# A change to a kernel

A Trainium2 kernel in Tile for eight cores. Each change is traced through the code before it is run; then its result is given, and at the end why.

## The inputs

From the reference program:

~~~python
D_MODEL = 1024
BATCH = 1
SEQ = 512
DEPTH = 2
CHUNK = 64
N_MIXERS = 2
EPS = 1e-6
A_HEADS = 16
A_HEAD_DIM = 64
A_KV_HEADS = 2
A_GROUP = A_HEADS // A_KV_HEADS
A_WINDOW = 128
A_WINDOW_CHUNKS = A_WINDOW // CHUNK
ROPE_THETA = 500000.0
ROPE_DIM = A_HEAD_DIM // 4
A_Q_COLS = A_HEADS * A_HEAD_DIM
A_KV_COLS = A_KV_HEADS * A_HEAD_DIM
A_IN_COLS = A_Q_COLS + 2 * A_KV_COLS
R_HEADS = 4
R_QK_DIM = D_MODEL // R_HEADS
R_V_DIM = 2 * D_MODEL // R_HEADS
R_ROT_BASE = 10000.0
R_QK_COLS = R_HEADS * R_QK_DIM
R_V_COLS = R_HEADS * R_V_DIM
R_IN_COLS = 2 * R_QK_COLS + 2 * R_V_COLS
D_FF = 2816
CONV_WIDTH = 3
N_A_LAYERS = (DEPTH + 1) // 2
N_B_LAYERS = DEPTH // 2
kernel_name = "hybrid_swa_sink_retention_convffn"
_drawn_inputs = setup_float32
def setup_float32(seed: int = 0) -> dict:
    key = jax.random.key(0)
    ks = jax.random.split(key, 14)
    f32 = jnp.float32
    def w(k, shape, fan_in):
        return jax.random.normal(k, shape, f32) * (fan_in ** -0.5)
    return {
        "x": jax.random.normal(ks[0], (BATCH, SEQ, D_MODEL), f32),
        "norm1_g": 1.0 + 0.02 * jax.random.normal(ks[1], (DEPTH, D_MODEL), f32),
        "norm2_g": 1.0 + 0.02 * jax.random.normal(ks[2], (DEPTH, D_MODEL), f32),
        "attn_w_qkv": w(ks[3], (N_A_LAYERS, D_MODEL, A_IN_COLS), D_MODEL),
        "attn_w_o": w(ks[4], (N_A_LAYERS, A_Q_COLS, D_MODEL), A_Q_COLS),
        "attn_q_gain": 1.0 + 0.02 * jax.random.normal(ks[5], (N_A_LAYERS, A_HEAD_DIM), f32),
        "attn_k_gain": 1.0 + 0.02 * jax.random.normal(ks[6], (N_A_LAYERS, A_HEAD_DIM), f32),
        "attn_sinks": 0.5 * jax.random.normal(ks[7], (N_A_LAYERS, A_HEADS), f32),
        "ret_w_in": w(ks[8], (N_B_LAYERS, D_MODEL, R_IN_COLS), D_MODEL),
        "ret_w_o": w(ks[9], (N_B_LAYERS, R_V_COLS, D_MODEL), R_V_COLS),
        "ffn_w_up": w(ks[10], (DEPTH, D_MODEL, 2 * D_FF), D_MODEL),
        "ffn_conv_w": w(ks[11], (DEPTH, CONV_WIDTH, 1, 2 * D_FF), CONV_WIDTH),
        "ffn_conv_b": 0.01 * jax.random.normal(ks[12], (DEPTH, 2 * D_FF), f32),
        "ffn_w_down": w(ks[13], (DEPTH, D_FF, D_MODEL), D_FF),
    }
def setup_float32(seed=0):
    import zlib
    import numpy as np
    out = dict(_drawn_inputs(seed))
    spreads = {}
    factors = {'attn_q_gain': 8.0,
     'attn_k_gain': 8.0,
     'attn_sinks': 8.0,
     'ffn_conv_b': 4.667,
     'norm2_g': 2.923}
    for name, (base, spread) in spreads.items():
        noise = np.random.default_rng([zlib.crc32(name.encode()), seed]).standard_normal(out[name].shape)
        drawn = base * np.exp(spread * noise) if base else spread * noise
        out[name] = __import__('jax').numpy.asarray(drawn.astype(out[name].dtype))
    for name, factor in factors.items():
        out[name] = (out[name] * factor).astype(out[name].dtype)
    return out
def setup_inputs():
    return {k: jnp.asarray(v).astype(jnp.bfloat16) for k, v in setup_float32(0).items()}
~~~

## The kernel

This version passes the check below. Parts that the changes do not touch are left out, as marked.

~~~python
import math
import numpy as np
import concourse.bass as bass
from concourse import mybir
BF = mybir.dt.bfloat16
F32 = mybir.dt.float32
F16 = mybir.dt.float16
ALU = mybir.AluOpType
AF = mybir.ActivationFunctionType
AX = mybir.AxisListType
P = 128
T = 512
D = 1024
NH = 2
TH = T // NH
KT = D // P
EPS = 1e-6
C = 8
FF = 2816
FS = FF // C
MP = [128, 128, 96]
SL = [8, 8, 6]
ALL = ("core_a", "core_b", "hbm")
def input_shard_spec():
    return {
        "attn_w_o": (None, None, ALL),
        "ret_w_o": (None, None, ALL),
        "ffn_w_down": (None, None, ALL),
    }
def _host_tables():
    import ml_dtypes
    f = np.float32
    bf = ml_dtypes.bfloat16
    pos = np.arange(T, dtype=f)
    inv = np.power(f(500000.0), -np.arange(8, dtype=f) * f(2.0) / f(16.0)).astype(f)
    ang = pos[:, None] * inv[None, :]
    ca, sa = np.cos(ang).astype(f), np.sin(ang).astype(f)
    arot = np.concatenate([ca, ca, -sa, sa], axis=1)
    arot = arot.reshape(4, P, 32).transpose(1, 0, 2).reshape(P, 128)
    inv = np.power(f(10000.0), -np.arange(128, dtype=f) * f(2.0) / f(256.0)).astype(f)
    ang = inv[:, None] * pos[None, :]
    rc, rs = np.cos(ang), np.sin(ang)
    ident = np.eye(P, dtype=f)
    pairs = np.zeros((P, 4), f)
    for r in range(C):
        pairs[r, r // 2] = 1
    cb = np.concatenate([ident, np.ones((P, P), f), pairs], axis=1).astype(bf)
    rr = np.concatenate([rc, rs], axis=1).astype(bf)
    lg = np.log1p(-np.power(f(2.0), f(-5.0) - np.arange(4, dtype=f))).astype(f)
    s = np.arange(P)[:, None]
    t = np.arange(T)[None, :]
    ok = (s // 64) <= (t // 64)
    dec = np.where(ok[None], np.exp(lg[:, None, None] * np.abs(t - s)[None].astype(f)), 0.0) / 16.0
    return arot.astype(f), cb, rr, dec.astype(f)
def kernel(tc, ins, outs):
    nc = tc.nc
    out = outs[0]
    x = ins["x"]
    arot_np, cb_np, rr_np, dec_np = _host_tables()
    arot_d = nc.inline_tensor(arot_np, name="arot_tab")
    cb_d = nc.inline_tensor(cb_np, name="cb_tab")
    rr_d = nc.inline_tensor(rr_np, name="rr_tab")
    dec_d = nc.inline_tensor(dec_np, name="dec_tab")
    sp, ac = nc.sync, nc.scalar
    V, A, PE, G = nc.vector, nc.scalar, nc.tensor, nc.gpsimd
    pid_s = sp.partition_id()
    pid_a = ac.partition_id()
    from contextlib import ExitStack
    es = ExitStack()
    with es:
        ET = mybir.EngineType
        es.enter_context(tc.manual_schedule(engines={ET.PE, ET.DVE, ET.Activation, ET.Pool}))
        cp = es.enter_context(tc.sbuf_pool(name="cp", bufs=1))
        wk = es.enter_context(tc.sbuf_pool(name="wk", bufs=2))
        early_cm = tc.sbuf_pool(name="early", bufs=1)
        ea = early_cm.__enter__()
        pm = es.enter_context(tc.psum_pool(name="pm", bufs=5))
        pst = es.enter_context(tc.psum_pool(name="pst", bufs=2))
        pw = es.enter_context(tc.psum_pool(name="pw", bufs=1))
        def ct(name, shape, dt=BF, tag=None):
            return cp.tile(shape, dt, name=name, tag=tag or name)
        def et(name, shape, dt=BF, bufs=2):
            return ea.tile(shape, dt, name=name, tag=name, bufs=bufs)
        def mm(o, l, r, st, sp_):
            PE.matmul(o, l, r, start=st, stop=sp_)
        wz = ct("wz", [P, 512])
        V.memset(wz[:], 0.0)
        wps = pw.tile([P, 512], F32, name="warm")
        def warm(n, w=512):
            ps = wps
            for _ in range(n):
                mm(ps[:, 0:w], wz[:, 0:P], wz[:, 0:w], True, True)
        xt = [et(f"xt{i}", [P, D], bufs=1) for i in range(4)]
        wq = et("wq", [P, KT, 256], bufs=1)
        wo = ct("wo", [P, KT, P])
        cb = ct("cb", [P, 260])
        arot = ct("arot", [P, 4, 32], F32)
        rr = ct("rr", [P, 2, T])
        dec = ct("dec", [P, T], F32)
        xown = ct("xown", [P, 4, P])
        wup = [[ct(f"wup0{ab}", [P, KT, FS]) for ab in range(2)], None]
        wdn = [ct("wdn0", [P, 22, P]), None]
        wri = [ct(f"wri{n}", [P, KT, 256]) for n in range(4)]
        wro = ct("wro", [P, 16, P])
        grow = ct("grow", [11, P])
        crow = ct("crow", [16, FS])
        Gt = ct("Gt", [P, 2, 16])
        gcr = ct("gcr", [P, 2])
        gcol = ct("gcol", [P, 2], F32)
        grot = ct("grot", [P, 2, 32], F32)
        arg = ct("arg", [P, 4, 2, 32], F32)
        sk = ct("sk", [P, 2])
        ident = cb[:, 0:128]
        ones = cb[:, 128:256]
        pairs = cb[0:8, 256:260]
        sp.dma_start(out=cb[:], in_=cb_d[:, :])
        for i in range(2):
            sp.dma_start(out=xt[i][:], in_=x[0, i * P:(i + 1) * P, :])
        wqd = ins["attn_w_qkv"]
        kv_a = pid_a // 4
        ac.dma_start(out=wq[:, :, 0:128], in_=wqd[0, :, bass.ds(pid_a * 128, 128)].rearrange("(k p) c -> p k c", p=P))
        ac.dma_start(out=wq[:, :, 128:192], in_=wqd[0, :, bass.ds(kv_a * 64 + 1024, 64)].rearrange("(k p) c -> p k c", p=P))
        ac.dma_start(out=wq[:, :, 192:256], in_=wqd[0, :, bass.ds(kv_a * 64 + 1152, 64)].rearrange("(k p) c -> p k c", p=P))
        sp.dma_start(out=grow[0:8, :], in_=ins["norm1_g"][0, :].rearrange("(k c) -> k c", c=P))
        for i in range(2, 4):
            sp.dma_start(out=xt[i][:], in_=x[0, i * P:(i + 1) * P, :])
        for a, nm_ in enumerate(("attn_q_gain", "attn_k_gain")):
            sp.dma_start(out=Gt[:, a, :], in_=ins[nm_][0:1, 0:16].broadcast_to([P, 16]))
            for b in range(2):
                sp.dma_start(out=gcr[b * 64:b * 64 + 64, a:a + 1], in_=ins[nm_][0:1, :].rearrange("o c -> c o"))
        sp.dma_start(out=arot[:], in_=arot_d[:, :].rearrange("p (t c) -> p t c", c=32))
        sp.dma_start(out=sk[:], in_=ins["attn_sinks"][0:1, bass.ds(pid_s * 2, 2)].broadcast_to([P, 2]))
        sp.dma_start(out=wo[:], in_=ins["attn_w_o"][0].rearrange("(p k) c -> p k c", p=P))
        sp.dma_start(out=xown[:], in_=x[0, :, bass.ds(pid_s * 128, 128)].rearrange("(t p) c -> p t c", p=P))
        sp.dma_start(out=grow[8:9, :], in_=ins["norm2_g"][0:1, bass.ds(pid_s * 128, 128)])
        sp.dma_start(out=grow[9:10, :], in_=ins["norm1_g"][1:2, bass.ds(pid_s * 128, 128)])
        sp.dma_start(out=grow[10:11, :], in_=ins["norm2_g"][1:2, bass.ds(pid_s * 128, 128)])
        def load_up(l):
            for ab in range(2):
                sp.dma_start(out=wup[l][ab][:],
                             in_=ins["ffn_w_up"][l, :, bass.ds(pid_s * FS + ab * FF, FS)].rearrange("(k p) c -> p k c", p=P))
        def load_down(l):
            src = ins["ffn_w_down"][l].rearrange("(r q) c -> r q c", r=C)
            for j in range(3):
                sp.dma_start(out=wdn[l][:, 8 * j:8 * j + SL[j], :],
                             in_=src[:, j * P:j * P + MP[j], :].rearrange("r (p a) c -> r p a c", p=16))
        wrd = ins["ret_w_in"]
        hd_s = pid_s // 2
        def gate(dst, src):
            G.tensor_copy(dst, src)
        def load_ri(n, src=None):
            if src is not None:
                gate(wri[n][0:1, 0, 0:1], src)
            off = [hd_s * 256, hd_s * 256 + 1024, pid_s * 256 + 2048, pid_s * 256 + 4096][n]
            sp.dma_start(out=wri[n][:], in_=wrd[0, :, bass.ds(off, 256)].rearrange("(k p) c -> p k c", p=P))
        def load_rd(src):
            gate(rr[0:1, 0, 0:1], src)
            gate(dec[0:1, 0:1], src)
            sp.dma_start(out=rr[:], in_=rr_d[:, :].rearrange("p (a t) -> p a t", a=2))
            sp.dma_start(out=dec[:], in_=dec_d[bass.ds(hd_s, 1), :, :].rearrange("o p t -> (o p) t"))
        def load_ro(src):
            gate(wro[0:1, 0, 0:1], src)
            sp.dma_start(out=wro[:], in_=ins["ret_w_o"][0].rearrange("(k p) c -> p k c", p=P))
        load_up(0)
        load_ri(1)
        load_ri(0)
        for l in range(2):
            for ab in range(2):
                r0 = l * 8 + ab * 4
                sp.dma_start(out=crow[r0:r0 + 3, :], in_=ins["ffn_conv_w"][l, :, 0, bass.ds(pid_s * FS + ab * FF, FS)])
                sp.dma_start(out=crow[r0 + 3:r0 + 4, :], in_=ins["ffn_conv_b"][l:l + 1, bass.ds(pid_s * FS + ab * FF, FS)])
        load_down(0)
        warm(11)
        tg = pm.tile([P, 16], BF, name="mm")
        PE.transpose(tg[:, 0:8], grow[0:8, :], ident[0:8, 0:8])
        gc1 = ct("gc1", [P, 8], F32)
        V.tensor_copy(gc1[:], tg[:, 0:8])
        nsk = ct("nsk", [P, 2], F32)
        skf = ct("skf", [P, 2], F32)
# ... lines 180 to 183 left out
        V.memset(mexp[:, 1, :], -1.0)
        mexp8 = ct("mexp8", [P, 8], F32)
        V.memset(mexp8[:], -0.5)
        epsD = ct("epsD", [P, 2], F32)
        V.memset(epsD[:, 0:1], D * EPS)
        V.memset(epsD[:, 1:2], 512 * EPS)
        dgt = ct("dg", [P, 3, 3, P])
        dg = [dgt, dgt]
        wqs = et("wqs", [P, KT, 256], F16, bufs=1)
        id16 = ct("id16", [P, P], F16)
        go = ct("go", [P, NH, KT, TH])
        gx = [ct("gx0", [P, NH, C, TH]), ct("gx1", [P, NH, C, TH]), None]
        gst = [ct(f"gst{i}", [C, NH, TH]) for i in range(4)]
        gh = [ct("gh0", [P, NH, 22, TH], tag="gh"), None]
# ... lines 198 to 201 left out
        def open_cc(shared, n):
            nonlocal cc
            cm = tc.collective(replica_groups=groups, shared_outs=shared, sems=n)
            cc = cm.__enter__()
            sems[:] = list(cc.sems)
            return cm
        cm1 = open_cc([go[:], gx[0][:], gx[1][:], gst[0][:], gst[1][:], gh[0][:]], 16)
        def send(dst, src, pat, **kw):
            s = sems.pop(0)
            inc = cc.remote_dma_broadcast_einops(dst, src, remote_sem=s, repeat=pat, **kw)
            return s, inc, dst
        def recv(tok):
            s, inc, dst = tok
            cc.wait_inc(s, inc, acquire=[dst])
        xT = et("xT", [P, KT, T], bufs=1)
        qkT = et("qkT", [P, 2, T], F16, bufs=1)
        Vo = et("Vo", [P, 4, 64], bufs=1)
        Ve = et("Ve", [P, 5, 64], bufs=1)
        V.memset(Ve[:, 0, :], 0.0)
        x1 = ct("x1", [P, T], F32, tag="x1")
# ... lines 222 to 226 left out
        vr = ct("vr", [P, 4, 256])
        g32 = ct("g32", [P, 3], F32)
        cw = ct("cw", [P, 3, 16], F32)
        ss = et("ss", [P, 4], F32, 1)
        rsv = et("rsv", [P, 4], F32, 1)
# ... lines 232 to 234 left out
        pqs, trs = {}, {}
        def x_sq(tt):
            junk = et("junk", [P, D], BF, 1)
            A.activation(junk[:], xt[tt][:], AF.Square, accum_out=ss[:, tt:tt + 1])
        def x_tr(tt):
            tr = pm.tile([P, KT, P], BF, name="mm")
            for k in range(KT):
                PE.transpose(tr[:, k, :], xt[tt][:, k * P:(k + 1) * P], ident)
            trs[tt] = tr
        def x_ev(tt, eng):
            (A.copy if eng is A else V.tensor_copy)(xT[:, :, tt * P:(tt + 1) * P], trs[tt][:])
        def x_st(tt):
            G.tensor_scalar(sqs[tt][:, :, 64:65], ss[:, tt:tt + 1].unsqueeze(1).broadcast_to([P, 3, 1]), 64 * EPS / D, 64 * EPS * EPS, ALU.mult, ALU.add)
            G.tensor_scalar(rsv[:, tt:tt + 1], ss[:, tt:tt + 1], 1.0 / D, EPS, ALU.mult, ALU.add)
            G.tensor_tensor(rsv[:, tt:tt + 1], rsv[:, tt:tt + 1], mhalf[:, 0:1], ALU.pow)
        def at_qkv(tt):
            pq = pm.tile([P, 256], F32, name="mm")
            for k in range(KT):
                mm(pq[:], xT[:, k, tt * P:(tt + 1) * P], wqs[:, k, :], k == 0, k == KT - 1)
            pqs[tt] = pq
        def n_sq(tt):
            A.activation(sqs[tt][:, :, 0:64], pqs[tt][:, 0:192].rearrange("p (a d) -> p a d", d=64), AF.Square)
        def n_v(tt):
            A.mul(Vo[:, tt, :], pqs[tt][:, 192:256], rsv[:, tt:tt + 1])
        def n_ve(tt):
            G.tensor_copy(Ve[0:64, tt, :], Vo[0:64, tt, :])
            G.tensor_copy(Ve[64:128, tt + 1, :], Vo[64:128, tt, :])
        def n_red(tt):
            V.tensor_reduce(r3s[tt][:], sqs[tt][:], AX.X, ALU.add)
            G.tensor_tensor(r3s[tt][:], r3s[tt][:], mhalf[:], ALU.pow)
        def n_rot(tt):
            h, i = tt // 2, tt % 2
            pq, qb, r3 = pqs[tt], qbs[h], r3s[tt]
            V.tensor_tensor(qb[:, i, 0:2, :], pq[:, 0:128].rearrange("p (a d) -> p a d", d=64),
                            r3[:, 0:2].unsqueeze(2).broadcast_to([P, 2, 64]), ALU.mult)
            V.tensor_scalar(qb[:, i, 2:4, :], pq[:, 128:192].unsqueeze(1).broadcast_to([P, 2, 64]), r3[:, 2:3], None, ALU.mult)
            t1 = et("t1", [P, 4, 16], F32)
            t2 = et("t2", [P, 4, 16], F32)
            q4 = qb[:, i, :, :].rearrange("p (a e) d -> p a e d", e=2)
            ar = lambda c, n: arg[:, tt, :, c:c + n].unsqueeze(2).broadcast_to([P, 2, 2, n])
            v4 = lambda t, c, n: t[:, :, c:c + n].rearrange("p (a e) d -> p a e d", e=2)
            V.tensor_tensor(v4(t1, 0, 16), q4[:, :, :, 0:16], ar(0, 16), ALU.mult)
            V.tensor_tensor(v4(t2, 0, 8), q4[:, :, :, 8:16], ar(16, 8), ALU.mult)
            V.tensor_tensor(v4(t2, 8, 8), q4[:, :, :, 0:8], ar(24, 8), ALU.mult)
            V.tensor_tensor(qb[:, i, :, 0:16], t1[:], t2[:], ALU.add)
        def s_tr(h):
            qb = qbs[h]
            tr = pm.tile([P, 2, 2, P], F16, name="mm")
            for i in range(2):
                for a in range(2):
                    PE.transpose(tr[:, a, i, :], qb[:, i, 2 * a:2 * a + 2, :].rearrange("p a d -> p (a d)"), id16[:])
            for a in range(2):
                A.activation(qkT[:, a, h * TH:(h + 1) * TH], tr[:, a, :, :].rearrange("p i t -> p (i t)"), AF.Copy, scale=gcol[:, a:a + 1])
        sst = [dict(mx=et("mx", [P, 2, 2], F32), nm=et("nm", [P, 2, 2], F32), sm=et("sm", [P, 2, 2], F32),
                    ex=et("ex", [P, 2, 2], F32), p=et("p", [P, 2, 2, P], BF), sc=[]) for _ in range(2)]
        def s_mm(h):
            for hd in range(2):
                s_ = pm.tile([P, 2, P], F32, name="mm")
                sst[h]["sc"].append(s_)
                q0, k0 = qkT[hd * 64:hd * 64 + 64, 0, :], qkT[hd * 64:hd * 64 + 64, 1, :]
                if h == 0:
                    V.memset(s_[0:64, 0, 64:128], -1e30)
                for i in range(2):
                    t0 = (2 * h + i) * P
                    mm(s_[64:128, i, :], q0[:, t0 + 64:t0 + 128], k0[:, t0:t0 + 128], True, True)
                    mm(s_[0:64, i, 0:64], q0[:, t0:t0 + 64], k0[:, t0:t0 + 64], True, True)
                    if t0:
                        mm(s_[0:64, i, 64:128], q0[:, t0:t0 + 64], k0[:, t0 - 64:t0], True, True)
        def s_max(h):
            t = sst[h]
            for hd in range(2):
                V.tensor_reduce(t["mx"][:, hd, :], t["sc"][hd][:], AX.X, ALU.max)
                V.tensor_scalar(t["nm"][:, hd, :], t["mx"][:, hd, :], -8.0, nsk[:, hd:hd + 1], ALU.mult, ALU.min)
        def s_exp(h, hd):
            t = sst[h]
            for i in range(2):
                A.activation(t["p"][:, hd, i, :], t["sc"][hd][:, i, :], AF.Exp, bias=t["nm"][:, hd, i:i + 1], scale=8.0,
                             accum_out=t["sm"][:, hd, i:i + 1])
            A.activation(t["ex"][:, hd, :], t["nm"][:, hd, :], AF.Exp, bias=skf[:, hd:hd + 1])
        def s_nrm(h, hd):
            t = sst[h]
            sm = t["sm"][:, hd, :]
            V.tensor_tensor(sm, sm, t["ex"][:, hd, :], ALU.add)
            V.reciprocal(sm, sm)
            for i in range(2):
                V.tensor_scalar(t["p"][:, hd, i, :], t["p"][:, hd, i, :], t["sm"][:, hd, i:i + 1], None, ALU.mult)
        def o_tr(h):
            p_ = sst[h]["p"]
            tr = pm.tile([P, 2, 2, P], BF, name="mm")
            for hd in range(2):
                for i in range(2):
                    PE.transpose(tr[:, hd, i, :], p_[:, hd, i, :], ident)
            pT = et("pT", [P, 2, 2, P], BF)
            V.tensor_copy(pT[:], tr[:])
            sst[h]["pT"] = pT
        def o_pv(h):
            pT = sst[h]["pT"]
            po = pm.tile([P, 2, P], F32, name="mm")
            for hd in range(2):
                o = po[hd * 64:hd * 64 + 64, :, :]
                for i in range(2):
                    tt = 2 * h + i
                    mm(o[:, i, 64:128], Vo[:, tt, :], pT[:, hd, i, 64:128], True, True)
                    mm(o[:, i, 0:64], Ve[:, tt, :], pT[:, hd, i, 0:64], True, True)
            oT = wk.tile([P, TH], BF, name="oT")
            A.copy(oT[:], po[:].rearrange("p i t -> p (i t)"))
            return send(go[:, h, :, :], oT[:], "R (p a) f -> S (R p) a f", sizes={"p": 16}), oT
        xg_t = {}
        def out_mm(h, tok):
            recv(tok)
            ps = pm.tile([P, TH], F32, name="mm")
            for i in range(2):
                tt = 2 * h + i
                mm(ps[:, i * P:(i + 1) * P], xown[:, tt, :], ident, i == 0, False)
            for k in range(KT):
                mm(ps[:], wo[:, k, :], go[:, h, k, :], False, k == KT - 1)
            return ps
        def xu_pay(h, ps, xprev, xn, gi):
            sl = slice(h * TH, (h + 1) * TH)
            pay = wk.tile([P, TH], BF, name="pay")
            sq = wk.tile([P, TH], BF, name="sqx")
            if xprev is None:
                V.tensor_scalar(pay[:], ps[:], g32[:, gi:gi + 1], None, ALU.mult)
                A.activation(sq[:], ps[:], AF.Square)
                V.tensor_copy(xn[:, sl], ps[:])
            else:
                V.scalar_tensor_tensor(pay[:], ps[:], g32[:, gi:gi + 1], xg_t[h][:], ALU.mult, ALU.add)
                V.tensor_tensor(xn[:, sl], ps[:], xprev[:, sl], ALU.add)
                A.activation(sq[:], xn[:, sl], AF.Square)
            return send(gx[gi][:, h, :, :], pay[:], "R p f -> S p R f"), sq
        def xu_st(h, xn, sq, sti, gnext=None):
            sl = slice(h * TH, (h + 1) * TH)
            st = pst.tile([P, TH], F32, name="st")
            mm(st[0:1, :], ones[:, 0:1], sq[:], True, True)
            pay2 = wk.tile([1, TH], BF, name="pay2")
            A.copy(pay2[:], st[0:1, :])
            tok = send(gst[sti][:, h, :], pay2[:], "R p f -> S (R p) f")
            if gnext is not None:
                xg_t[h] = wk.tile([P, TH], F32, name="xg")
                A.mul(xg_t[h][:], xn[:, sl], g32[:, gnext:gnext + 1])
            return tok, pay2
        def rs_a(h, tok, sti, sq=False):
            if tok is not None:
                recv(tok)
            st = pst.tile([P, 2], F32, name="st")
            for i in range(2):
                mm(st[:, i:i + 1], gst[sti][:, h, i * P:(i + 1) * P], ones[0:8, 0:1], True, True)
            n = 2 if sq else 1
            xe = wk.tile([P, 2], F32, name="xe")
            A.activation(xe[:], st[:], AF.Identity, bias=epsD[:, 0:1])
            rb = wk.tile([P, n, 2], BF, name=f"rb{n}")
            G.tensor_tensor(rb[:], xe[:].unsqueeze(1).broadcast_to([P, n, 2]), mexp[:, 0:n, :], ALU.pow)
            return rb
        def rs_b(rb, n):
            bc = pst.tile([P, n, TH], F32, name="st")
            for a in range(n):
                for i in range(2):
                    mm(bc[:, a, i * P:(i + 1) * P], rb[:, a, i:i + 1].broadcast_to([P, P]), ident, True, True)
            r = wk.tile([P, n, TH], F32, name=f"rstd{n}")
            A.copy(r[:], bc[:])
            return r
        class Up:
            def __init__(self, l, h, gi):
                self.l, self.h, self.gi = l, h, gi
                self.b, self.cb, self.ta, self.ga, self.toks = {}, {}, {}, {}, []
                self.o = 2 + h * TH
                self.up = lambda j: u[l][0:MP[j], 2 * j:2 * j + 2, :]
                self.c = lambda j, ab, tap: cw[0:MP[j], j, l * 8 + ab * 4 + tap:l * 8 + ab * 4 + tap + 1]
            def mm(self, j, ab):
                if ab == 0:
                    self.b[j] = pm.tile([P, 2, TH], F32, name="mm")
                for k in range(KT):
                    mm(self.b[j][0:MP[j], ab, :], wup[self.l][ab][:, k, j * P:j * P + MP[j]], gx[self.gi][:, self.h, k, :], k == 0, k == KT - 1)
            def ev(self, j):
                o, mp = self.o, MP[j]
                V.tensor_tensor(self.up(j)[:, :, o:o + TH], self.b[j][0:mp, :, :], self.r[0:mp, 0, :].unsqueeze(1).broadcast_to([mp, 2, TH]), ALU.mult)
                self.ta[j] = wk.tile([P, TH], F32, name="cva")
                A.mul(self.ta[j][0:mp, :], self.up(j)[:, 0, o:o + TH], self.c(j, 0, 2))
            def cbm(self, j):
                mp, o = MP[j], self.o
                self.cb[j] = pm.tile([P, TH], F32, name="mm")
                for tap in range(3):
                    mm(self.cb[j][0:mp, :], dg[self.l][0:mp, j, tap, 0:mp], self.up(j)[:, 1, o - 2 + tap:o - 2 + tap + TH], tap == 0, tap == 2)
            def tap(self, j):
                mp, o = MP[j], self.o
                ta = self.ta[j]
                V.scalar_tensor_tensor(ta[0:mp, :], self.up(j)[:, 0, o - 1:o - 1 + TH], self.c(j, 0, 1), ta[0:mp, :], ALU.mult, ALU.add)
                V.scalar_tensor_tensor(ta[0:mp, :], self.up(j)[:, 0, o - 2:o - 2 + TH], self.c(j, 0, 0), ta[0:mp, :], ALU.mult, ALU.add)
                self.ga[j] = wk.tile([P, TH], BF, name="ga")
                A.activation(self.ga[j][0:mp, :], ta[0:mp, :], AF.Gelu, bias=self.c(j, 0, 3))
            def prod(self, j):
                mp = MP[j]
                hb = wk.tile([P, TH], BF, name=f"hb{j}")
                V.scalar_tensor_tensor(hb[0:mp, :], self.cb[j][0:mp, :], self.c(j, 1, 3), self.ga[j][0:mp, :], ALU.add, ALU.mult)
                self.toks.append(send(gh[self.l][:, self.h, 8 * j:8 * j + SL[j], :], hb[0:mp, :], "R (p a) f -> S (R p) a f", sizes={"p": 16}))
        def make_diag(l):
            for j in range(3):
                for tap in range(3):
                    c0 = l * 8 + 4 + tap
                    G.tensor_scalar(dg[l][0:MP[j], j, tap, :], ident[0:MP[j], :], cw[0:MP[j], j, c0:c0 + 1], None, ALU.mult)
        def ffn_up(l, toks, gi, sti, mid=lambda: None, fill=lambda: None):
            ua, ub = Up(l, 0, gi), Up(l, 1, gi)
            recv(toks[0][0])
            ua.mm(0, 0)
            rb = rs_a(0, toks[0][1], sti)
            ua.mm(0, 1)
            ua.mm(1, 0)
            ua.r = rs_b(rb, 1)
            ua.ev(0)
            mid()
            ua.mm(1, 1)
            ua.ev(1)
            ua.tap(0)
            ua.mm(2, 0)
            ua.cbm(0)
            ua.prod(0)
            ua.mm(2, 1)
            ua.ev(2)
            ua.cbm(1)
            ua.tap(1)
            ua.prod(1)
            fill()
            recv(toks[1][0])
            ub.mm(0, 0)
            rb = rs_a(1, toks[1][1], sti)
            ua.cbm(2)
            ua.tap(2)
            ub.mm(0, 1)
            ua.prod(2)
            ub.r = rs_b(rb, 1)
            ub.ev(0)
            ub.mm(1, 0)
            ub.mm(1, 1)
            ub.ev(1)
            ub.tap(0)
            ub.mm(2, 0)
            ub.cbm(0)
            ub.prod(0)
            ub.mm(2, 1)
            ub.ev(2)
            ub.cbm(1)
            ub.tap(1)
            ub.prod(1)
            return ua, ub
        def up_tail(ub):
            ub.cbm(2)
            ub.tap(2)
            ub.prod(2)
        def down_mm(l, h, ps, j, tok):
            recv(tok)
            for k in range(8 * j, 8 * j + SL[j]):
                mm(ps[:], wdn[l][:, k, :], gh[l][:, h, k, :], k == 0, k == 21)
        class Ret:
            def __init__(self, h):
                self.h = h
                self.sl = slice(h * TH, (h + 1) * TH)
                self.b = {}
            def proj(self, n):
                h = self.h
                self.b[n] = pm.tile([P, 2, TH], F32, name="mm")
                for m in range(2):
                    for k in range(KT):
                        if n == 2:
                            mm(self.b[n][:, m, :], gx[1][:, h, k, m * P:(m + 1) * P], wri[2][:, k, :], k == 0, k == KT - 1)
                        else:
                            mm(self.b[n][:, m, :], wri[n][:, k, m * P:(m + 1) * P], gx[1][:, h, k, :], k == 0, k == KT - 1)
# ... lines 501 to 514 left out
            def vev(self):
                A.copy(vr[:, 2 * self.h:2 * self.h + 2, :], self.b[2][:])
            def gev(self):
                self.gs = lt("gs", [P, 2, TH], F32)
                self.th = lt("th", [P, 2, TH], F32)
                V.tensor_tensor(self.gs[:], self.b[3][:], self.r[:, 0, :].unsqueeze(1).broadcast_to([P, 2, TH]), ALU.mult)
                A.activation(self.th[:], self.gs[:], AF.Tanh, scale=0.5)
            def gate(self):
                V.scalar_tensor_tensor(self.gs[:], self.th[:], 1.0, self.gs[:], ALU.add, ALU.mult)
            def score(self):
# ... lines 525 to 527 left out
                for j in range(self.nj):
                    lo = max(0, j * P - h * TH)
                    n = TH - lo
                    ps = pm.tile([P, TH], F32, name="mm")
# ... lines 532 to 537 left out
            def pv(self):
                h = self.h
                pay = lt("payr", [P, 2, TH], BF)
                self.sq = lt("sqo", [P, 2, TH], BF)
                bank = pm.tile([P, 2, TH], F32, name="mm")
                for m in range(2):
                    for j in range(self.nj):
                        sd, lo, n = self.sds[j]
                        mm(bank[:, m, lo:TH], vr[:, j, m * P:(m + 1) * P], sd[:, 0:n], j == 0, j == self.nj - 1)
                V.scalar_tensor_tensor(pay[:], self.gs[:], 0.5 * math.sqrt(512.0), bank[:], ALU.mult, ALU.mult)
                A.activation(self.sq[:], bank[:], AF.Square)
                self.tg = send(late["gr"][:, h, :, :, :], pay[:], "R p m f -> S p R m f")
            def stat(self):
                st = pst.tile([P, TH], F32, name="st")
                for m in range(2):
                    mm(st[0:1, :], ones[:, 0:1], self.sq[:, m, :], m == 0, m == 1)
                pay2 = wk.tile([1, TH], BF, name="pay2")
                A.copy(pay2[:], st[0:1, :])
                self.ts = send(gst[2][:, self.h, :], pay2[:], "R p f -> S (R p) f")
            def out_st(self):
                h = self.h
                recv(self.ts)
                st = pst.tile([P, 2, 4], F32, name="st")
                for i in range(2):
                    mm(st[:, i, :], gst[2][:, h, i * P:(i + 1) * P], pairs, True, True)
                xe = wk.tile([P, 8], F32, name="xe8")
                A.activation(xe[:], st[:].rearrange("p i a -> p (i a)"), AF.Identity, bias=epsD[:, 1:2])
                self.rt = wk.tile([P, 8], F32, name="rt8")
                G.tensor_tensor(self.rt[:], xe[:], mexp8[:], ALU.pow)
            def out(self):
# ... lines 568 to 570 left out
                for i in range(2):
                    bank = pm.tile([P, 4, P], F32, name="mm")
# ... lines 573 to 577 left out
                ps = pm.tile([P, TH], F32, name="mm")
                acc = [None, None]
                for a in range(4):
                    for i in range(2):
                        nx = wk.tile([P, P], BF if a == 3 else F32, name=f"racb{i}" if a == 3 else f"rac{i}")
                        sc_ = self.rt[:, 4 * i + a:4 * i + a + 1]
                        if acc[i] is None:
                            V.tensor_scalar(nx[:], banks[i][:, a, :], sc_, None, ALU.mult)
                        else:
                            V.scalar_tensor_tensor(nx[:], banks[i][:, a, :], sc_, acc[i][:], ALU.mult, ALU.add)
                        acc[i] = nx
                for i in range(2):
                    mm(ps[:, i * P:(i + 1) * P], acc[i][:], ident, True, True)
                return ps
        def fin_mm(h, pss, j, toks):
            recv(toks[j])
            for i in range(2):
                for k in range(8 * j, 8 * j + SL[j]):
                    mm(pss[i][:], gh[1][:, h, k, i * P:(i + 1) * P], wdn[1][:, k, :], False, k == 21)
        def fin_res(h):
            pss = [pm.tile([P, P], F32, name="mm") for _ in range(2)]
            for i in range(2):
                tt = 2 * h + i
                mm(pss[i][:], x3b[:, tt * P:(tt + 1) * P], ident, True, False)
            return pss
        def fin_out(h, pss):
            for i in range(2):
                tt = 2 * h + i
                fo = wk.tile([P, P], BF, name="fo")
                V.tensor_copy(fo[:], pss[i][:])
                tok = send(late["gf"][:, tt, :, :], fo[:], "R p f -> S p R f")
                recv(tok)
                sp.dma_start(out=out[0, tt * P:(tt + 1) * P, :], in_=late["gf"][:, tt, :, :].rearrange("p r f -> p (r f)"))
        H2 = range(NH)
        V.tensor_copy(id16[:], ident)
        x_sq(0)
        x_tr(0)
        x_ev(0, V)
        x_sq(1)
        x_tr(1)
        x_ev(1, V)
        x_st(0)
        x_st(1)
        x_tr(2)
        x_ev(2, A)
        for k in range(KT):
            V.tensor_scalar(wqs[:, k, :], wq[:, k, :], gc1[:, k:k + 1], None, ALU.mult)
        at_qkv(0)
        at_qkv(1)
        for c_, d_, n_ in ((0, 0, 16), (16, 8, 8), (24, 0, 8)):
            G.tensor_copy(grot[:, :, c_:c_ + n_], Gt[:, :, d_:d_ + n_])
        G.tensor_tensor(arg[:], arot[:].unsqueeze(2).broadcast_to([P, 4, 2, 32]), grot[:].unsqueeze(1).broadcast_to([P, 4, 2, 32]), ALU.mult)
        x_sq(2)
        n_sq(0)
        n_red(0)
        n_v(0)
        x_tr(3)
        x_ev(3, V)
        n_sq(1)
        n_red(1)
        n_v(1)
        x_st(2)
        at_qkv(2)
        at_qkv(3)
        n_rot(0)
        n_sq(2)
        n_red(2)
        n_v(2)
        x_sq(3)
        n_rot(1)
        G.tensor_copy(gcol[:], gcr[:])
        G.memset(gcol[0:16, :], 1.0)
        G.memset(gcol[64:80, :], 1.0)
        G.tensor_scalar(nsk[:], sk[:], -1.0, None, ALU.mult)
        G.tensor_copy(skf[:], sk[:])
        x_st(3)
        s_tr(0)
        s_mm(0)
        n_sq(3)
        n_red(3)
        n_v(3)
        n_rot(2)
        n_ve(0)
        n_ve(1)
        s_max(0)
        s_exp(0, 0)
        s_exp(0, 1)
        n_rot(3)
        s_nrm(0, 0)
        s_nrm(0, 1)
        s_tr(1)
        o_tr(0)
        n_ve(2)
        n_ve(3)
        s_mm(1)
        a = [None, None]
        a[0], oT = o_pv(0)
        s_max(1)
        s_exp(1, 0)
        s_exp(1, 1)
        s_nrm(1, 0)
        s_nrm(1, 1)
        o_tr(1)
        a[1], oT = o_pv(1)
        tg = pm.tile([P, 16], BF, name="mm")
        PE.transpose(tg[:, 0:11], grow[0:11, :], ident[0:11, 0:11])
        V.tensor_scalar(g32[:], tg[:, 8:11], 32.0, None, ALU.mult)
        tg = pm.tile([P, 3, 16], BF, name="mm")
        for j in range(3):
            PE.transpose(tg[0:MP[j], j, :], crow[:, j * P:j * P + MP[j]], ident[0:16, 0:16])
        V.tensor_copy(cw[:, 0:2, :], tg[:, 0:2, :])
        V.tensor_copy(cw[0:96, 2, :], tg[0:96, 2, :])
        A.activation(skf[0:1, 0:1], mhalf[0:1, 0:1], AF.Gelu)
        early_cm.__exit__(None, None, None)
        la = es.enter_context(tc.sbuf_pool(name="late", bufs=1))
        def lt(name, shape, dt=BF, bufs=2):
            return la.tile(shape, dt, name=name, tag=name, bufs=bufs)
        wup[1] = [lt(f"wup1{ab}", [P, KT, FS], bufs=1) for ab in range(2)]
        wdn[1] = lt("wdn1", [P, 22, P], bufs=1)
        b = [[None, None], [None, None]]
        ps = out_mm(0, a[0])
        b[0][0], sq = xu_pay(0, ps, None, x1, 0)
        b[0][1], _ = xu_st(0, x1, sq, 0, 1)
        make_diag(0)
        ps = out_mm(1, a[1])
        b[1][0], sq = xu_pay(1, ps, None, x1, 0)
        b[1][1], p2 = xu_st(1, x1, sq, 0, 1)
        load_rd(p2[0:1, 0:1])
        load_ri(2, p2[0:1, 0:1])
        load_ri(3, p2[0:1, 0:1])
        ua, ub = ffn_up(0, b, 0, 0)
        psa = pm.tile([P, TH], F32, name="mm")
        for j in range(2):
            down_mm(0, 0, psa, j, ua.toks[j])
# ... lines 712 to 715 left out
        psb = pm.tile([P, TH], F32, name="mm")
        down_mm(0, 1, psb, 0, ub.toks[0])
        d[0][1], _ = xu_st(0, x2, sq, 1, 2)
        down_mm(0, 1, psb, 1, ub.toks[1])
        down_mm(0, 1, psb, 2, ub.toks[2])
        d[1][0], sq = xu_pay(1, psb, x1, x2, 1)
        d[1][1], p2 = xu_st(1, x2, sq, 1, 2)
        for t_ in (*wup[1], wdn[1]):
            gate(t_[0:1, 0, 0:1], p2[0:1, 0:1])
        load_ro(p2[0:1, 0:1])
        load_up(1)
        load_down(1)
        e0, e1 = Ret(0), Ret(1)
        recv(d[0][0])
        e0.proj(1)
        rb = rs_a(0, d[0][1], 1, True)
# ... lines 732 to 741 left out
        late["gf"] = ct("gf", [P, 4, C, P], tag="go")
        gx[2] = ct("gx2", [P, NH, C, TH], tag="gx0")
        gh[1] = ct("gh1", [P, NH, 22, TH], tag="gh")
        late["x3"] = ct("x3", [P, T], F32, tag="x1")
        u[1] = ct("u1", [P, 6, T + 2], tag="u")
        G.memset(u[1][:, :, 0:2], 0.0)
        make_diag(1)
        cm2 = open_cc([late["gr"][:], late["gf"][:], gx[2][:], gst[2][:], gst[3][:], gh[1][:]], 18)
        es.callback(lambda: cm2.__exit__(None, None, None))
        e0.proj(3)
        e0.gev()
        e0.score()
        e0.gate()
        e1.proj(1)
        rb = rs_a(1, None, 1, True)
# ... lines 757 to 766 left out
        e1.score()
        e1.gate()
        e0.out_st()
        ps = e0.out()
# ... lines 771 to 776 left out
        def mid():
            e1.out_st()
            ps = e1.out()
            g[1][0], mid.sq = xu_pay(1, ps, x2, late["x3"], 2)
        def fill():
            g[1][1], _ = xu_st(1, late["x3"], mid.sq, 3)
            A.copy(x3b[:, TH:T], late["x3"][:, TH:T])
# ... lines 784 to 795 left out
~~~

## The check

Each version is built for the chip and then run in the instruction-level simulator with its race detector on. The run must end, and the outputs must be finite and agree with the reference within bounds. A version can fail by a data race, a semaphore race, a deadlock, NaN or inf, wrong values, a read of memory that it has not written, or a refusal by the build. The simulator fills memory that was never written with NaN and refuses most reads of bytes that still belong to an earlier tile. Tile gives a tile its slot at its first write; tiles of one tag take their slots in the order in which the code first writes them, while other ready work may be reordered; a deadlock over slots is found when the kernel is built. The race detector takes semaphore waits and drains, with what follows from them, as order. Queue order serves between TensorE's matmuls and transposes, except in the row-tile case below; on another engine it does not order a compute instruction's write after an earlier compute instruction's read, whatever the distance. It also counts as data races, when nothing orders them, two engines on one PSUM bank and 32-partition quadrant, reads included; two matmuls from different row tiles of one tiling mode into one bank and quadrant; and two Pool instructions in which different Q7 cores both read or both write the same 16 partitions, the cores being counted from each operand's start partition. A wait on an engine's compute instruction covers its earlier compute instructions. Most reads of SBUF or PSUM bytes last written under another tensor's name are refused, padding included.

## Change 1, to the kernel above

~~~diff
--- before.py
+++ after.py
@@ -51,13 +51,13 @@
     t = np.arange(T)[None, :]
     ok = (s // 64) <= (t // 64)
     dec = np.where(ok[None], np.exp(lg[:, None, None] * np.abs(t - s)[None].astype(f)), 0.0) / 16.0
-    return arot.astype(f), cb, rr, dec.astype(f)
+    cb = np.concatenate([np.ascontiguousarray(cb).view(f), arot.astype(f)], axis=1)
+    return cb, rr, dec.astype(f)
 def kernel(tc, ins, outs):
     nc = tc.nc
     out = outs[0]
     x = ins["x"]
-    arot_np, cb_np, rr_np, dec_np = _host_tables()
-    arot_d = nc.inline_tensor(arot_np, name="arot_tab")
+    cb_np, rr_np, dec_np = _host_tables()
     cb_d = nc.inline_tensor(cb_np, name="cb_tab")
     rr_d = nc.inline_tensor(rr_np, name="rr_tab")
     dec_d = nc.inline_tensor(dec_np, name="dec_tab")
@@ -93,8 +93,8 @@
         xt = [et(f"xt{i}", [P, D], bufs=1) for i in range(4)]
         wq = et("wq", [P, KT, 256], bufs=1)
         wo = ct("wo", [P, KT, P])
-        cb = ct("cb", [P, 260])
-        arot = ct("arot", [P, 4, 32], F32)
+        cbf = ct("cb", [P, 258], F32)
+        cb = cbf[:, 0:130].bitcast(BF)
         rr = ct("rr", [P, 2, T])
         dec = ct("dec", [P, T], F32)
         xown = ct("xown", [P, 4, P])
@@ -102,10 +102,9 @@
         wdn = [ct("wdn0", [P, 22, P]), None]
         wri = [ct(f"wri{n}", [P, KT, 256]) for n in range(4)]
         wro = ct("wro", [P, 16, P])
-        grow = ct("grow", [11, P])
+        grow = ct("grow", [13, P])
         crow = ct("crow", [16, FS])
         Gt = ct("Gt", [P, 2, 16])
-        gcr = ct("gcr", [P, 2])
         gcol = ct("gcol", [P, 2], F32)
         grot = ct("grot", [P, 2, 32], F32)
         arg = ct("arg", [P, 4, 2, 32], F32)
@@ -113,7 +112,8 @@
         ident = cb[:, 0:128]
         ones = cb[:, 128:256]
         pairs = cb[0:8, 256:260]
-        sp.dma_start(out=cb[:], in_=cb_d[:, :])
+        arot = cbf[:, 130:258].rearrange("p (t c) -> p t c", c=32)
+        sp.dma_start(out=cbf[:], in_=cb_d[:, :])
         for i in range(2):
             sp.dma_start(out=xt[i][:], in_=x[0, i * P:(i + 1) * P, :])
         wqd = ins["attn_w_qkv"]
@@ -121,20 +121,23 @@
         ac.dma_start(out=wq[:, :, 0:128], in_=wqd[0, :, bass.ds(pid_a * 128, 128)].rearrange("(k p) c -> p k c", p=P))
         ac.dma_start(out=wq[:, :, 128:192], in_=wqd[0, :, bass.ds(kv_a * 64 + 1024, 64)].rearrange("(k p) c -> p k c", p=P))
         ac.dma_start(out=wq[:, :, 192:256], in_=wqd[0, :, bass.ds(kv_a * 64 + 1152, 64)].rearrange("(k p) c -> p k c", p=P))
+        for a, nm_ in enumerate(("attn_q_gain", "attn_k_gain")):
+            ac.dma_start(out=Gt[:, a, :], in_=ins[nm_][0:1, 0:16].broadcast_to([P, 16]))
         sp.dma_start(out=grow[0:8, :], in_=ins["norm1_g"][0, :].rearrange("(k c) -> k c", c=P))
         for i in range(2, 4):
             sp.dma_start(out=xt[i][:], in_=x[0, i * P:(i + 1) * P, :])
         for a, nm_ in enumerate(("attn_q_gain", "attn_k_gain")):
-            sp.dma_start(out=Gt[:, a, :], in_=ins[nm_][0:1, 0:16].broadcast_to([P, 16]))
-            for b in range(2):
-                sp.dma_start(out=gcr[b * 64:b * 64 + 64, a:a + 1], in_=ins[nm_][0:1, :].rearrange("o c -> c o"))
-        sp.dma_start(out=arot[:], in_=arot_d[:, :].rearrange("p (t c) -> p t c", c=32))
+            sp.dma_start(out=grow[11 + a:12 + a, :].rearrange("o (e d) -> o e d", e=2),
+                         in_=ins[nm_][0:1, :].unsqueeze(1).broadcast_to([1, 2, 64]))
+        sp.dma_start(out=grow[8:10, :], in_=ins["norm2_g"][0:2, bass.ds(pid_s * 128, 128)])
+        sp.dma_start(out=grow[10:11, :], in_=ins["norm1_g"][1:2, bass.ds(pid_s * 128, 128)])
         sp.dma_start(out=sk[:], in_=ins["attn_sinks"][0:1, bass.ds(pid_s * 2, 2)].broadcast_to([P, 2]))
+        for ab in range(2):
+            c_ = bass.ds(pid_s * FS + ab * FF, FS)
+            sp.dma_start(out=crow[ab * 6:ab * 6 + 6, :], in_=ins["ffn_conv_w"][:, :, 0, c_].rearrange("l t c -> (l t) c"))
+            sp.dma_start(out=crow[12 + ab * 2:14 + ab * 2, :], in_=ins["ffn_conv_b"][:, c_])
         sp.dma_start(out=wo[:], in_=ins["attn_w_o"][0].rearrange("(p k) c -> p k c", p=P))
         sp.dma_start(out=xown[:], in_=x[0, :, bass.ds(pid_s * 128, 128)].rearrange("(t p) c -> p t c", p=P))
-        sp.dma_start(out=grow[8:9, :], in_=ins["norm2_g"][0:1, bass.ds(pid_s * 128, 128)])
-        sp.dma_start(out=grow[9:10, :], in_=ins["norm1_g"][1:2, bass.ds(pid_s * 128, 128)])
-        sp.dma_start(out=grow[10:11, :], in_=ins["norm2_g"][1:2, bass.ds(pid_s * 128, 128)])
         def load_up(l):
             for ab in range(2):
                 sp.dma_start(out=wup[l][ab][:],
@@ -164,11 +167,6 @@
         load_up(0)
         load_ri(1)
         load_ri(0)
-        for l in range(2):
-            for ab in range(2):
-                r0 = l * 8 + ab * 4
-                sp.dma_start(out=crow[r0:r0 + 3, :], in_=ins["ffn_conv_w"][l, :, 0, bass.ds(pid_s * FS + ab * FF, FS)])
-                sp.dma_start(out=crow[r0 + 3:r0 + 4, :], in_=ins["ffn_conv_b"][l:l + 1, bass.ds(pid_s * FS + ab * FF, FS)])
         load_down(0)
         warm(11)
         tg = pm.tile([P, 16], BF, name="mm")
@@ -187,8 +185,7 @@
         epsD = ct("epsD", [P, 2], F32)
         V.memset(epsD[:, 0:1], D * EPS)
         V.memset(epsD[:, 1:2], 512 * EPS)
-        dgt = ct("dg", [P, 3, 3, P])
-        dg = [dgt, dgt]
+        dg = [ct("dg0", [P, 3, 3, P]), None]
         wqs = et("wqs", [P, KT, 256], F16, bufs=1)
         id16 = ct("id16", [P, P], F16)
         go = ct("go", [P, NH, KT, TH])
@@ -245,6 +242,7 @@
             (A.copy if eng is A else V.tensor_copy)(xT[:, :, tt * P:(tt + 1) * P], trs[tt][:])
         def x_st(tt):
             G.tensor_scalar(sqs[tt][:, :, 64:65], ss[:, tt:tt + 1].unsqueeze(1).broadcast_to([P, 3, 1]), 64 * EPS / D, 64 * EPS * EPS, ALU.mult, ALU.add)
+        def x_rs(tt):
             G.tensor_scalar(rsv[:, tt:tt + 1], ss[:, tt:tt + 1], 1.0 / D, EPS, ALU.mult, ALU.add)
             G.tensor_tensor(rsv[:, tt:tt + 1], rsv[:, tt:tt + 1], mhalf[:, 0:1], ALU.pow)
         def at_qkv(tt):
@@ -399,7 +397,7 @@
                 self.b, self.cb, self.ta, self.ga, self.toks = {}, {}, {}, {}, []
                 self.o = 2 + h * TH
                 self.up = lambda j: u[l][0:MP[j], 2 * j:2 * j + 2, :]
-                self.c = lambda j, ab, tap: cw[0:MP[j], j, l * 8 + ab * 4 + tap:l * 8 + ab * 4 + tap + 1]
+                self.c = lambda j, ab, tap: ccol(l, j, ab, tap)
             def mm(self, j, ab):
                 if ab == 0:
                     self.b[j] = pm.tile([P, 2, TH], F32, name="mm")
@@ -427,11 +425,13 @@
                 hb = wk.tile([P, TH], BF, name=f"hb{j}")
                 V.scalar_tensor_tensor(hb[0:mp, :], self.cb[j][0:mp, :], self.c(j, 1, 3), self.ga[j][0:mp, :], ALU.add, ALU.mult)
                 self.toks.append(send(gh[self.l][:, self.h, 8 * j:8 * j + SL[j], :], hb[0:mp, :], "R (p a) f -> S (R p) a f", sizes={"p": 16}))
-        def make_diag(l):
-            for j in range(3):
+        def ccol(l, j, ab, tap):
+            c_ = 12 + ab * 2 + l if tap == 3 else ab * 6 + l * 3 + tap
+            return cw[0:MP[j], j, c_:c_ + 1]
+        def make_diag(l, js):
+            for j in js:
                 for tap in range(3):
-                    c0 = l * 8 + 4 + tap
-                    G.tensor_scalar(dg[l][0:MP[j], j, tap, :], ident[0:MP[j], :], cw[0:MP[j], j, c0:c0 + 1], None, ALU.mult)
+                    V.tensor_scalar(dg[l][0:MP[j], j, tap, :], ident[0:MP[j], :], ccol(l, j, 1, tap), None, ALU.mult)
         def ffn_up(l, toks, gi, sti, mid=lambda: None, fill=lambda: None):
             ua, ub = Up(l, 0, gi), Up(l, 1, gi)
             recv(toks[0][0])
@@ -617,76 +617,85 @@
         x_tr(1)
         x_ev(1, V)
         x_st(0)
+        x_rs(0)
         x_st(1)
+        x_rs(1)
+        for c_, d_, n_ in ((0, 0, 16), (16, 8, 8), (24, 0, 8)):
+            G.tensor_copy(grot[:, :, c_:c_ + n_], Gt[:, :, d_:d_ + n_])
+        G.tensor_tensor(arg[:], arot.unsqueeze(2).broadcast_to([P, 4, 2, 32]), grot[:].unsqueeze(1).broadcast_to([P, 4, 2, 32]), ALU.mult)
         x_tr(2)
+        for k in range(KT):
+            if k < 6:
+                V.tensor_scalar(wqs[:, k, :], wq[:, k, :], gc1[:, k:k + 1], None, ALU.mult)
+            else:
+                A.mul(wqs[:, k, :], wq[:, k, :], gc1[:, k:k + 1])
         x_ev(2, A)
-        for k in range(KT):
-            V.tensor_scalar(wqs[:, k, :], wq[:, k, :], gc1[:, k:k + 1], None, ALU.mult)
         at_qkv(0)
         at_qkv(1)
-        for c_, d_, n_ in ((0, 0, 16), (16, 8, 8), (24, 0, 8)):
-            G.tensor_copy(grot[:, :, c_:c_ + n_], Gt[:, :, d_:d_ + n_])
-        G.tensor_tensor(arg[:], arot[:].unsqueeze(2).broadcast_to([P, 4, 2, 32]), grot[:].unsqueeze(1).broadcast_to([P, 4, 2, 32]), ALU.mult)
-        x_sq(2)
         n_sq(0)
         n_red(0)
-        n_v(0)
+        x_sq(2)
         x_tr(3)
         x_ev(3, V)
         n_sq(1)
         n_red(1)
+        x_sq(3)
+        x_st(2)
+        x_st(3)
+        n_v(0)
         n_v(1)
-        x_st(2)
         at_qkv(2)
         at_qkv(3)
+        tg = pm.tile([P, 16], BF, name="mm")
+        PE.transpose(tg[:, 0:13], grow[0:13, :], ident[0:13, 0:13])
         n_rot(0)
         n_sq(2)
         n_red(2)
-        n_v(2)
-        x_sq(3)
+        V.tensor_scalar(g32[:, 0:1], tg[:, 8:9], 32.0, None, ALU.mult)
+        V.tensor_scalar(g32[:, 1:2], tg[:, 10:11], 32.0, None, ALU.mult)
+        V.tensor_scalar(g32[:, 2:3], tg[:, 9:10], 32.0, None, ALU.mult)
+        V.tensor_copy(gcol[:], tg[:, 11:13])
+        V.memset(gcol[0:16, :], 1.0)
+        V.memset(gcol[64:80, :], 1.0)
         n_rot(1)
-        G.tensor_copy(gcol[:], gcr[:])
-        G.memset(gcol[0:16, :], 1.0)
-        G.memset(gcol[64:80, :], 1.0)
+        n_sq(3)
+        n_red(3)
+        s_tr(0)
+        s_mm(0)
+        x_rs(2)
+        x_rs(3)
         G.tensor_scalar(nsk[:], sk[:], -1.0, None, ALU.mult)
         G.tensor_copy(skf[:], sk[:])
-        x_st(3)
-        s_tr(0)
-        s_mm(0)
-        n_sq(3)
-        n_red(3)
+        n_v(2)
         n_v(3)
+        tg = pm.tile([P, 3, 16], BF, name="mm")
+        for j in range(3):
+            PE.transpose(tg[0:MP[j], j, :], crow[:, j * P:j * P + MP[j]], ident[0:16, 0:16])
         n_rot(2)
-        n_ve(0)
-        n_ve(1)
         s_max(0)
         s_exp(0, 0)
         s_exp(0, 1)
         n_rot(3)
+        n_ve(0)
+        n_ve(1)
+        n_ve(2)
+        n_ve(3)
         s_nrm(0, 0)
         s_nrm(0, 1)
         s_tr(1)
         o_tr(0)
-        n_ve(2)
-        n_ve(3)
         s_mm(1)
         a = [None, None]
         a[0], oT = o_pv(0)
         s_max(1)
         s_exp(1, 0)
         s_exp(1, 1)
+        V.tensor_copy(cw[:, 0:2, :], tg[:, 0:2, :])
+        V.tensor_copy(cw[0:96, 2, :], tg[0:96, 2, :])
         s_nrm(1, 0)
         s_nrm(1, 1)
         o_tr(1)
         a[1], oT = o_pv(1)
-        tg = pm.tile([P, 16], BF, name="mm")
-        PE.transpose(tg[:, 0:11], grow[0:11, :], ident[0:11, 0:11])
-        V.tensor_scalar(g32[:], tg[:, 8:11], 32.0, None, ALU.mult)
-        tg = pm.tile([P, 3, 16], BF, name="mm")
-        for j in range(3):
-            PE.transpose(tg[0:MP[j], j, :], crow[:, j * P:j * P + MP[j]], ident[0:16, 0:16])
-        V.tensor_copy(cw[:, 0:2, :], tg[:, 0:2, :])
-        V.tensor_copy(cw[0:96, 2, :], tg[0:96, 2, :])
         A.activation(skf[0:1, 0:1], mhalf[0:1, 0:1], AF.Gelu)
         early_cm.__exit__(None, None, None)
         la = es.enter_context(tc.sbuf_pool(name="late", bufs=1))
@@ -694,14 +703,17 @@
             return la.tile(shape, dt, name=name, tag=name, bufs=bufs)
         wup[1] = [lt(f"wup1{ab}", [P, KT, FS], bufs=1) for ab in range(2)]
         wdn[1] = lt("wdn1", [P, 22, P], bufs=1)
+        dg[1] = lt("dg1", [P, 3, 3, P], bufs=1)
         b = [[None, None], [None, None]]
         ps = out_mm(0, a[0])
         b[0][0], sq = xu_pay(0, ps, None, x1, 0)
         b[0][1], _ = xu_st(0, x1, sq, 0, 1)
-        make_diag(0)
+        make_diag(0, [0, 1])
         ps = out_mm(1, a[1])
         b[1][0], sq = xu_pay(1, ps, None, x1, 0)
         b[1][1], p2 = xu_st(1, x1, sq, 0, 1)
+        make_diag(0, [2])
+        make_diag(1, [0, 1, 2])
         load_rd(p2[0:1, 0:1])
         load_ri(2, p2[0:1, 0:1])
         load_ri(3, p2[0:1, 0:1])
@@ -720,8 +732,10 @@
         down_mm(0, 1, psb, 2, ub.toks[2])
         d[1][0], sq = xu_pay(1, psb, x1, x2, 1)
         d[1][1], p2 = xu_st(1, x2, sq, 1, 2)
-        for t_ in (*wup[1], wdn[1]):
+        for t_ in wup[1]:
             gate(t_[0:1, 0, 0:1], p2[0:1, 0:1])
+        for j in range(3):
+            gate(wdn[1][0:1, 8 * j, 0:1], p2[0:1, 0:1])
         load_ro(p2[0:1, 0:1])
         load_up(1)
         load_down(1)
@@ -745,7 +759,6 @@
         late["x3"] = ct("x3", [P, T], F32, tag="x1")
         u[1] = ct("u1", [P, 6, T + 2], tag="u")
         G.memset(u[1][:, :, 0:2], 0.0)
-        make_diag(1)
         cm2 = open_cc([late["gr"][:], late["gf"][:], gx[2][:], gst[2][:], gst[3][:], gh[1][:]], 18)
         es.callback(lambda: cm2.__exit__(None, None, None))
         e0.proj(3)
~~~

### Trace

1. The hunks in order.
   - Host tables: `cb` becomes float32, 130 words of bf16 pairs plus 128 of `arot`. On chip there is one tile `cbf` [P,258]; `cb` and `arot` become views.
   - `grow` has 13 rows, `gcr` goes, and the `Gt` loads move to the ac queue.
   - `crow` rows are repacked and loaded earlier.
   - `dg` splits into `dg0` and a late `dg1`.
   - `x_st` splits into `x_st` and `x_rs`.
   - `ccol` is new, and `make_diag` moves to V with a list of j.
   - The prologue is reordered: `wqs` k=6,7 on A, `gcol` and `g32` from PSUM, both `tg` tiles (tag "mm", 5 slots) earlier, `n_ve` later.
   - `make_diag(1)` comes before the first `ffn_up`; `wdn[1]` gets three gates.

2. Packed table. `cb` is a contiguous bf16 array [128,260], so `.view(f)` gives [128,130], and concatenation with 128 gives 258, matching `ct("cb", [P, 258], F32)`. Do the bytes survive? The DMA is float32 to float32, so it does not cast. A pair such as (1,0) is a subnormal word, but a copy does no arithmetic on it. `cbf[:, 0:130].bitcast(BF)` has 260 columns, so `pairs` at 256:260 is its end. `arot` is words 130 to 257 in the old layout. All reads are under the one tensor that the DMA wrote; starts are byte 0, 256, 512 and 520, each aligned to its dtype.

3. `grow` rows. 0:8 hold `norm1_g[0]`, 8:10 `norm2_g[0:2]`, 10 `norm1_g[1]`, 11 and 12 the gains. The gain destination [1,128] is viewed as [1,2,64], and the source [1,64] is repeated to [1,2,64]; partition stays in dim 0, and only the source repeats. All 13 rows are written before `PE.transpose(tg[:, 0:13], grow[0:13, :], ident[0:13, 0:13])`.
   - An odd count: the Trainium skill's PSUM page says a 2-byte transpose with an odd count zeroes the half-word after the last element. That is column 13 of 16, which nobody reads.
   - `g32` takes columns 8, 10, 9: `norm2_g[0]`, `norm1_g[1]`, `norm2_g[1]`. The old rows 8, 9, 10 held these in that sequence, so the swapped indices are right.
   - `gcol` takes columns 11:13. Column 11 starts at byte 22, element-aligned for a bf16 read on V. Partition p gets gain[p mod 64], as the two half loads of `gcr` gave. The two memsets of 0:16 and 64:80 follow on V, and `s_tr(0)` on A comes after them in the code, a dependency Tile tracks.

4. `crow`. `conv_w[:, :, 0, c_]` is [2,3,352]; merging l and t steps 5632 throughout, so the merge is regular. Rows: ab=0 0..5, ab=1 6..11; biases at 12,13 and 14,15. `ccol(0,j,0,2)` is 2; `ccol(1,j,1,0)` is 6+3=9; `ccol(1,j,1,3)` is 12+2+1=15. Each agrees with the loads. `cw[0:96,2,:]` is all that j=2 reads.

5. Which `tg` do the late `cw` copies read? `tg` is rebound to the `crow` tile after the copy into `gcol`, and nothing rebinds it before `V.tensor_copy(cw[:, 0:2, :], tg[:, 0:2, :])`. The functions between use local `tr`, `po`, `s_`. It is the right tile.

6. Slots of "mm", numbered by first write: norm tg 0; `x_tr` 0-2 are 1-3; `at_qkv` 0,1 are 4,5; `x_tr(3)` 6; `at_qkv` 2,3 are 7,8; grow tg 9; `s_tr(0)` 10; `s_mm(0)` 11,12; crow tg 13; `s_tr(1)` 14; `o_tr(0)` 15; `s_mm(1)` 16,17; `o_pv(0)` 18; `o_tr(1)` 19; `o_pv(1)` 20.
   - At 9: 4,5,7,8 live, 6 freed by `x_ev(3, V)`. Five exactly.
   - At 10: 4 freed by `n_rot(0)`, with `n_v(0)` already on A; 5 by `n_rot(1)`.
   - At 11 and 12, first written by V's memset: 7 and 8 live. 9 was freed by the `gcol` copy earlier on V, and 5 by `n_rot(1)`. Two slots are free.
   - At 13: 7,8,11,12 live; 10 is freed by A's two copies in `s_tr(0)`. Five exactly.
   - At 14: `n_rot(2)`, `n_rot(3)`, `s_exp(0,*)` have all been emitted; only 13 remains.
   - At 18: 13,16,17 live, fourth slot. At 19: `s_exp(1,*)` and the `cw` copies precede it.

7. Suspicion: would a strict rotation hang, with tile 12 waiting on tile 7, whose `n_rot(2)` is later on V? Slots are allocated from a free pool, and at 12 that pool holds a released slot, so no wait on tile 7 is formed.

8. Engine cycles. A: `n_sq(3)`, `s_tr(0)`, `n_v(2)`, `n_v(3)`. `n_v(2)` needs `x_rs(2)` on G, behind the pow of `n_red(3)`, which needs V's reduce, which needs `n_sq(3)`: earlier on A. V's `n_red(3)` follows `n_rot(1)`, which needs only `n_red(1)` and `arg`. `s_max(0)` needs `nsk`, on G after `x_rs(3)`, with nothing behind it that waits for V's later work. The `cw` copies on V wait only for tile 13. No cycle appears.

9. `sqs`, `r3s`, `qbs` are created in left-out lines. `x_st(3)` now precedes `n_red(2)`; if the tag had two slots, `sqs[3]` would need only `n_red(1)`, which precedes it. The sequence of `n_red` against `n_rot` is 2 before 1 and 3 before 2, as before. `rsv` columns are written by `x_rs(tt)` before each `n_v(tt)`.

10. `A.mul(wqs[:, k, :], wq[:, k, :], gc1[:, k:k + 1])` is bf16 SBUF in, fp16 SBUF out, fp32 [P,1] scale: legal for ScalarE. k=0..5 on V, 6 and 7 on A cover all eight slices before `at_qkv(0)`.

11. `n_ve(0..3)` on G now follow `n_v(3)` and still precede `o_pv(0)`. `Ve[64:128, tt + 1]` for tt=0..3 and `Ve[0:64, tt]` leave slot 0's upper half at the memset zero. On Pool, the start-64 copies read and write bytes no full-width Pool instruction touches; removing the Pool memset at `gcol[64:80]` even removes such a pair.

12. `dg1` is 2304 bytes in the late pool. It is first written by `make_diag(1, [0, 1, 2])` on V, after every early tile's last access has been emitted, so the wait for the old bytes looks backward only. `dg0` j=0,1 then j=2 are written before `ua.cbm(2)`. Reads stay in `0:mp`. The V operands `ident` and `ccol` both start at partition 0, and V outputs are in SBUF.

13. Gates: `wdn[1][0:1, 8 * j, 0:1]` writes 0, 8, 16 of 22, one inside each of `load_down(1)`'s DMAs. `p2` is written by then. rot is left out, and out and score are partly left out; the diff changes none of their printed lines.

14. Weighing: no fault found. The riskiest new access is the crow `tg`, held from before `s_max(0)` to after `s_exp(1,1)` in a five-slot tag. It is closed by `V.tensor_copy(gcol[:], tg[:, 11:13])`, which frees tile 9 before `s_mm(0)`, and by the free slot at each later first write. The forecast is a pass; the remaining risk lies in the byte views and the slot choice.

Verdict before the run: it passes the check (chance of passing: 85 in 100).

### Result

The version passed the check.

## Why change 1 passed

A near version produced NaN or inf:

~~~text
concourse.bass_interp.WorkerFailure: Worker process crashed during simulation: 1 (exit code 1), 2 (exit code 1), 3 (exit code 1), 4 (exit code 1), 5 (exit code 1), 7 (exit code 1)
Worker 1 raised bass_rust.NonfiniteError: cb_tab has 946 nan elements, 1.4322916666666665%
(The other workers' errors are in this exception's `raised`, and on stderr.)
~~~

From that version to this one:

~~~diff
--- before.py
+++ after.py
@@ -52,5 +52,5 @@
     ok = (s // 64) <= (t // 64)
     dec = np.where(ok[None], np.exp(lg[:, None, None] * np.abs(t - s)[None].astype(f)), 0.0) / 16.0
-    cb = np.concatenate([cb, np.ascontiguousarray(arot.astype(f)).view(bf)], axis=1)
+    cb = np.concatenate([np.ascontiguousarray(cb).view(f), arot.astype(f)], axis=1)
     return cb, rr, dec.astype(f)
 def kernel(tc, ins, outs):
@@ -94,5 +94,6 @@
         wq = et("wq", [P, KT, 256], bufs=1)
         wo = ct("wo", [P, KT, P])
-        cb = ct("cb", [P, 516])
+        cbf = ct("cb", [P, 258], F32)
+        cb = cbf[:, 0:130].bitcast(BF)
         rr = ct("rr", [P, 2, T])
         dec = ct("dec", [P, T], F32)
@@ -112,6 +113,6 @@
         ones = cb[:, 128:256]
         pairs = cb[0:8, 256:260]
-        arot = cb[:, 260:516].bitcast(F32).rearrange("p (t c) -> p t c", c=32)
-        sp.dma_start(out=cb[:], in_=cb_d[:, :])
+        arot = cbf[:, 130:258].rearrange("p (t c) -> p t c", c=32)
+        sp.dma_start(out=cbf[:], in_=cb_d[:, :])
         for i in range(2):
             sp.dma_start(out=xt[i][:], in_=x[0, i * P:(i + 1) * P, :])
@@ -242,4 +243,5 @@
         def x_st(tt):
             G.tensor_scalar(sqs[tt][:, :, 64:65], ss[:, tt:tt + 1].unsqueeze(1).broadcast_to([P, 3, 1]), 64 * EPS / D, 64 * EPS * EPS, ALU.mult, ALU.add)
+        def x_rs(tt):
             G.tensor_scalar(rsv[:, tt:tt + 1], ss[:, tt:tt + 1], 1.0 / D, EPS, ALU.mult, ALU.add)
             G.tensor_tensor(rsv[:, tt:tt + 1], rsv[:, tt:tt + 1], mhalf[:, 0:1], ALU.pow)
@@ -616,5 +618,7 @@
         x_ev(1, V)
         x_st(0)
+        x_rs(0)
         x_st(1)
+        x_rs(1)
         for c_, d_, n_ in ((0, 0, 16), (16, 8, 8), (24, 0, 8)):
             G.tensor_copy(grot[:, :, c_:c_ + n_], Gt[:, :, d_:d_ + n_])
@@ -638,4 +642,5 @@
         x_sq(3)
         x_st(2)
+        x_st(3)
         n_v(0)
         n_v(1)
@@ -658,5 +663,6 @@
         s_tr(0)
         s_mm(0)
-        x_st(3)
+        x_rs(2)
+        x_rs(3)
         G.tensor_scalar(nsk[:], sk[:], -1.0, None, ALU.mult)
         G.tensor_copy(skf[:], sk[:])
~~~

The change could most easily have broken in the packed constant table, which holds bf16 and float32 data in one tensor with one dtype.

The near version declared it bf16: `np.ascontiguousarray(arot.astype(f)).view(bf)`. The low 16 bits of a float32 cosine or sine are mantissa bits. Read as bf16, some have all exponent bits set and a nonzero fraction, and are NaN: the low half of a cosine just below 1, for one, can be 0xFF81 to 0xFFFF. The message matches: `cb_tab has 946 nan elements`, and 946 of 128 x 516 = 66048 is 1.4323%. It names the table itself, not a result computed from it.

This version packs the other way, with `np.ascontiguousarray(cb).view(f)`. The bf16 half holds only 0 and 1, so each pair is a finite word: zero, a subnormal for (1, 0), 1.0 for (0, 1), about 1.002 for (1, 1). The `arot` words are genuine float32 values. The on-chip views follow: `cbf[:, 0:130].bitcast(BF)` gives 260 bf16 columns and `cbf[:, 130:258]` gives `arot`.

The rule is that what a plain DMA reads is tested for non-finite values in the dtype of the view through which it is read; the DMA reads `cb_d[:, :]` with no bitcast, so here that is the declared dtype. The DMA is a plain copy and the near kernel read `arot` back as F32, so harm on a chip is unlikely; not run.

The trace in hindsight. The forecast was right. Step 2 decided it, but in part: it settled layout, bytes and the subnormal word, and never asked whether every element is finite in the dtype in which the DMA reads it, which is where the near version stopped.

False: step 8, `n_rot(1)`, "which needs only `n_red(1)` and `arg`"; it also reads `pqs[1]`, written by `at_qkv(1)`. The conclusion stands, since those matmuls are earlier. Also false in part: step 1's "`n_ve` later"; `n_ve(0)` and `n_ve(1)` move later, but `n_ve(2)` and `n_ve(3)` move earlier, from after `o_tr(0)` to before `s_nrm(0, 0)`. Step 11 argues over bytes, while the check counts partitions: the start-64 copies put Q7 cores 0 to 3 on partitions 64 to 127, where full-width Pool instructions have cores 4 to 7, and the trace did not show what orders the two.

Step 9 rests on left-out lines (`sqs`, `r3s`, `qbs`) and guesses two slots. Step 7 rests on a free-pool reading of slot allocation. The pass settles that this build found no slot deadlock and that these orders raised no race in the simulator.

To carry over. When constants of two dtypes are packed into one table, check that every element is finite in the dtype of each view through which it is read, which is the table's declared dtype where the read takes no bitcast: float32 bytes seen as bf16 can be NaN, while bf16 zeros and ones paired into float32 words are finite.
